# A change to a kernel

A Trainium2 kernel in raw Bass. Each change is traced through the code before it is run; then its result is given, and at the end why.

## The inputs

From the reference program:

~~~python
D_MODEL = 1024
BATCH = 1
SEQ = 1024
DEPTH = 2
DEC_BATCH = 8
DEC_SEQ = 4
PAST_LEN = 256
PAGE_SIZE = 128
N_MIXERS = 2
N_CONV_LAYERS = (DEPTH + 1) // 2
N_ATTN_LAYERS = DEPTH // 2
N_HEADS = 16
HEAD_DIM = D_MODEL // N_HEADS
CONV_WIDTH = 3
D_FF = 2816
Q_BLOCK = 128
NORM_EPS = 1e-6
SB_BIAS_MEAN = -6.0
kernel_name = "hybrid_shortconv_stickbreaking_convffn_step"
_drawn_inputs = setup_inputs
def setup_inputs(seed: int = 0) -> dict:
    key = jax.random.key(seed)
    ks = jax.random.split(key, 24)
    n_pages = PAST_LEN // PAGE_SIZE
    n_used = DEC_BATCH * n_pages
    n_pool = (5 * n_used + 3) // 4
    nrm = jax.random.normal
    f32 = jnp.float32
    d, w = D_MODEL, CONV_WIDTH
    perm = jax.random.permutation(ks[0], n_pool)[:n_used]
    page_table = perm.reshape(DEC_BATCH, n_pages).astype(jnp.int32)
    return {
        "x_prompt": nrm(ks[1], (BATCH, SEQ, d), f32),
        "x_sample": nrm(ks[2], (DEC_BATCH, DEC_SEQ, d), f32),
        "cache_k": nrm(ks[3], (N_ATTN_LAYERS, n_pool, PAGE_SIZE, N_HEADS, HEAD_DIM), f32),
        "cache_v": nrm(ks[4], (N_ATTN_LAYERS, n_pool, PAGE_SIZE, N_HEADS, HEAD_DIM), f32),
        "state_conv": nrm(ks[5], (N_CONV_LAYERS, DEC_BATCH, w - 1, d), f32),
        "state_ffn": nrm(ks[6], (DEPTH, DEC_BATCH, w - 1, D_FF), f32),
        "page_table": page_table,
        "norm_mix": 1.0 + 0.02 * nrm(ks[7], (DEPTH, d), f32),
        "norm_ffn": 1.0 + 0.02 * nrm(ks[8], (DEPTH, d), f32),
        "norm_final": 1.0 + 0.02 * nrm(ks[9], (d,), f32),
        "w_sc_in": nrm(ks[10], (N_CONV_LAYERS, d, 3 * d), f32) * d ** -0.5,
        "w_sc_dw": nrm(ks[11], (N_CONV_LAYERS, w, d), f32) * w ** -0.5,
        "w_sc_out": nrm(ks[12], (N_CONV_LAYERS, d, d), f32) * d ** -0.5,
        "w_qkv": nrm(ks[13], (N_ATTN_LAYERS, d, 3 * d), f32) * d ** -0.5,
        "w_o": nrm(ks[14], (N_ATTN_LAYERS, d, d), f32) * d ** -0.5,
        "sb_bias": SB_BIAS_MEAN + 0.5 * nrm(ks[19], (N_ATTN_LAYERS, N_HEADS), f32),
        "w_ffn_up": nrm(ks[15], (DEPTH, d, 2 * D_FF), f32) * d ** -0.5,
        "w_ffn_dw": nrm(ks[16], (DEPTH, w, D_FF), f32) * w ** -0.5,
        "b_ffn_dw": 0.01 * nrm(ks[17], (DEPTH, D_FF), f32),
        "w_ffn_down": nrm(ks[18], (DEPTH, D_FF, d), f32) * D_FF ** -0.5,
    }
def setup_inputs(seed=0):
    import zlib
    import numpy as np
    out = dict(_drawn_inputs(seed))
    spreads = {}
    factors = {'norm_final': 8.123,
     'sb_bias': 29.728,
     'b_ffn_dw': 8.0,
     'cache_k': 8.0,
     'cache_v': 8.0,
     'w_o': 8.0}
    for name, (base, spread) in spreads.items():
        noise = np.random.default_rng([zlib.crc32(name.encode()), seed]).standard_normal(out[name].shape)
        drawn = base * np.exp(spread * noise) if base else spread * noise
        out[name] = __import__('jax').numpy.asarray(drawn.astype(out[name].dtype))
    for name, factor in factors.items():
        out[name] = (out[name] * factor).astype(out[name].dtype)
    return out
~~~

## The kernel

This version passes the check below. Parts that the changes do not touch are left out, as marked.

~~~python
import concourse.bass as bass
from concourse import mybir
from contextlib import ExitStack
P = 128
D = 1024
KC = D // P
SEQ = 1024
NB, NT = 8, 4
NS = NB * NT
T = SEQ + NS
TJ = 3
TW = T // TJ
# ... lines 13 to 16 left out
PAGES, PG = 2, 128
PAST = PAGES * PG
EPS = 1e-6
MASKED = -1e30
N_SC_IN, N_SC_OUT, N_FFN, N_QKV, N_WO = 3 * KC, KC, 3 * FC, 3 * KC, KC
# ... lines 22 to 24 left out
T_QKV = T_FFN0 + N_FFN
T_WO = T_QKV + N_QKV
T_FFN1 = T_WO + N_WO
N_TILES = T_FFN1 + N_FFN
RAW, SPLIT = 2, 3
# ... lines 30 to 63 left out
RING, QUAD_BANK, MEAN_BANK = 6, 6, 7
WARM = 9
RING_BANK = [3, 4, 5, 0, 1, 2]
FIRST_BANK = RING_BANK + [0, 1, 2]
# ... lines 68 to 74 left out
STEPS = QT
# ... lines 76 to 79 left out
CHUNKS = 3 * TJ
PER_HEAD = 2 * STEPS
# ... lines 82 to 104 left out
def build(nc, x_in, weights, taps_sc, taps_ffn, state_sc, state_ffn, gains, bias_heads, bias_rows,
          cache_k, cache_v, pages, mask_new, ident_in, ident_b_in,
# ... lines 107 to 109 left out
    ds = bass.ds
    ctx = ExitStack()
    with ctx:
# ... lines 113 to 116 left out
        top = [base]
        def at(offset, name, shape, dt):
            return nc.alloc_sbuf_tensor_at(name, shape, dt, offset=offset)
        def size(shape, dt):
            n = 1
            for d in shape[1:]:
                n *= d
            return -(-n * (2 if dt == bf16 else 4) // 32) * 32
        def sb(name, shape, dt=f32):
            t = at(top[0], name, shape, dt)
            top[0] += size(shape, dt)
            assert top[0] <= base + arena, name
            return t
        x = sb("x", [P, KC, T])
        h_at = top[0]
# ... lines 132 to 137 stand in the diff
        mean = sb("mean", [P, P])
        ident = sb("ident", [P, P])
        ident_b = sb("ident_b", [P, P], bf16)
        new_b = sb("new_b", [P, NB // 2, NS], bf16)
        gain = sb("gain", [P, 5, KC])
        tap_sc = sb("tap_sc", [P, KC, CW + 1])
        tap_ffn = sb("tap_ffn", [P, 2 * FC, CW + 1])
        st_sc = sb("st_sc", [P, KC, NB, CW - 1])
        st_ffn = sb("st_ffn", [P, 2 * FC, NB, CW - 1])
        new_sc = sb("new_sc", [P, KC, (1 + NB) * (CW - 1)])
# ... lines 148 to 153 left out
        page_row = sb("page_row", [1, NB * PAGES], i32)
        rstd = sb("rstd", [P, T])
        overlay = top[0]
        mixed = sb("mixed", [P, KC, T])
        after_mixed = top[0]
        ext = [sb(f"ext{n}", [P, T + CW - 1]) for n in range(2)]
        smp = [sb(f"smp{n}", [P, NB, CW - 1 + NT]) for n in range(2)]
        y = [sb(f"y{n}", [P, T]) for n in range(2)]
        square = [sb(f"square{n}", [P, T]) for n in range(2)]
        total = sb("total", [P, T])
        c_gate = [sb(f"c_gate{n}", [P, T]) for n in range(2)]
        new_ffn = sb("new_ffn", [P, FC, (1 + NB) * (CW - 1)])
        rstd2 = total
        quad = sb("quad", [P, TW])
        after_ffn = top[0]
        top[0] = overlay
        a_hi = sb("a_hi", [P, 2, 2, T], f32r)
        a_lo = sb("a_lo", [P, 2, 2, T], f32r)
        assert top[0] == after_mixed
        q_s = sb("q_s", [P, KC, NS])
# ... lines 174 to 179 stand in the diff
        v_t = sb("v_t", [P, T])
        v_rows = sb("v_rows", [P, QT, P])
        w_second = [sb(f"w_second{h}", [P, 4, P]) for h in range(2)]
        sample_at = top[0]
        top[0] = base
        beta = [[sb(f"beta{n}{h}", [P, SEQ]) for h in range(2)] for n in range(2)]
        keep = [sb(f"keep{h}", [P, SEQ]) for h in range(2)]
        prod = sb("prod", [P, SEQ + 1])
        w_first = [sb(f"w_first{h}", [P, 4, P]) for h in range(2)]
        assert top[0] <= h_at
# ... lines 190 to 203 stand in the diff
        out = [bank[0], bank[1]]
        spare = bank[2]
        def result(s):
            return out[s][:, :, 0:TW]
        score = [out[1][:, 0:2, :].rearrange("p a b -> p (a b)"), spare[:, :, :].rearrange("p a b -> p (a b)")]
        def wide(t):
            return t.rearrange("p (a b) -> p a b", a=TJ)
# ... lines 211 to 215 left out
        attended = out[0][:, 1, :]
# ... lines 217 to 221 left out
        sample_bank = out[0][:, 0, :]
        def page_k(n):
            return pages_at[n // 2][:, :, 2 * PG * (n % 2):2 * PG * (n % 2) + 2 * PG]
# ... lines 225 to 230 left out
        def sem(name):
            return ctx.enter_context(nc.semaphore(name))
        raw_loaded = [sem(f"raw_loaded{n}") for n in range(RAW)]
        w_high = sem("w_high")
        w_split = sem("w_split")
# ... lines 236 to 266 left out
        lin_taken = sem("lin_taken")
# ... lines 268 to 270 left out
        k_stored = sem("k_stored")
# ... lines 272 to 291 left out
        v_ready = sem("v_ready")
        scored = sem("scored")
        beta_done = sem("beta_done")
        keep_done = sem("keep_done")
        scanned = sem("scanned")
        weighed = sem("weighed")
        turn_done = sem("turn_done")
        first_copied = sem("first_copied")
        second_copied = sem("second_copied")
        pv_done = sem("pv_done")
        page_k_in = [sem(f"page_k_in{n}") for n in range(4)]
        page_v_in = [sem(f"page_v_in{n}") for n in range(4)]
        page_ids = sem("page_ids")
        s_set = sem("s_set")
        s_scored = sem("s_scored")
        s_beta = sem("s_beta")
        s_keep = sem("s_keep")
        s_scan = sem("s_scan")
        s_weighed = sem("s_weighed")
        s_turned = sem("s_turned")
        s_wt = sem("s_wt")
        s_full = sem("s_full")
        s_vturned = sem("s_vturned")
        s_vnew = sem("s_vnew")
# ... lines 316 to 319 left out
        def store_y(engine, half):
            for j in range(TJ):
                for q in (half, half + 2):
# ... lines 323 to 330 left out
        def _(sp):
            def load_tile(n, slot):
                sp.wait_ge(w_split, n + 1)
                sp.dma_start(raw[slot][:, :], weights[ds(n, 1), :, :].rearrange("o p n -> p (o n)")).then_inc(raw_loaded[slot], 16)
            sp.sem_inc(w_split, RAW)
            load_tile(0, 0)
            for f in range(1, KC, 2):
                sp.dma_start(x[:, f, tokens(0)], x_in[f, :, tokens(0)]).then_inc(x_loaded[f], 16)
            for j in range(1, TJ):
                for g in range(2):
                    rows = slice(g * KC // 2, (g + 1) * KC // 2)
                    sp.dma_start(x[:, rows, tokens(j)],
                                 x_in[rows, :, tokens(j)].rearrange("f p t -> p f t")).then_inc(x_rest[j - 1][g], 16)
                if j == 1:
                    load_tile(1, 1)
            sp.dma_start(tap_sc[:, :, :], taps_sc).then_inc(consts, 16)
            sp.dma_start(st_sc[:, :, :, :], state_sc).then_inc(state_loaded, 16)
            sp.dma_start(page_row[:, :], pages).then_inc(page_ids, 16)
            sp.dma_start(tap_ffn[:, :, :], taps_ffn).then_inc(consts, 16)
            sp.dma_start(ident[:, :], ident_in).then_inc(consts, 16)
            sp.dma_start(ident_b[:, :], ident_b_in).then_inc(consts, 16)
            for n in range(2, UNROLL):
                load_tile(n, n % RAW)
            sp.dma_start(new_b[:, :, :], mask_new).then_inc(consts, 16)
            sp.dma_start(bias_h[:, 0, :], bias_heads).then_inc(consts, 16)
            sp.dma_start(bias_r[:, 0:1], bias_rows).then_inc(consts, 16)
            sp.dma_start(st_ffn[:, :, :, :], state_ffn).then_inc(state_loaded, 16)
            early = T_WO - 2
            assert early % UNROLL == 0
            with sp.Fori(1, early // UNROLL) as i:
                for u in range(UNROLL):
                    load_tile(i * UNROLL + u, u % RAW)
            sp.wait_ge(page_ids, 16)
            def page(n, g):
                return sp.value_load(page_row[0:1, n * PAGES + g:n * PAGES + g + 1],
                                     min_val=0, max_val=cache_k.shape[0] - 1)
# ... lines 367 to 394 stand in the diff
                sp.dma_start(x[:, f, :], x_spill[f, :, :]).then_inc(x_back, 16)
            load_tile(T_WO + 3, (T_WO + 3) % RAW)
            early = T_WO + 4
            rest = N_TILES - early
            with sp.Fori(0, rest // UNROLL) as i:
                for u in range(UNROLL):
                    load_tile(i * UNROLL + (early + u), u % RAW)
            for n in range(rest - rest % UNROLL, rest):
                load_tile(early + n, n % RAW)
            store_y(sp, 0)
        @block.gpsimd
        def _(pool):
            def split_tile(n, slot, ring, nth):
# ... lines 408 to 412 left out
                nc.gpsimd.tensor_tensor(w_lo[ring][:, :], raw[slot][:, :], w_hi[ring][:, :].bitcast(f32),
                                        ALU.subtract).then_inc(w_split, 1)
            pool.sem_inc(w_used, SPLIT - 1)
            pool.wait_ge(raw_loaded[0], 16)
            for half in range(2):
                cols = slice(half * D // 2, (half + 1) * D // 2)
                nc.gpsimd.tensor_copy(w_hi[0][:, cols], raw[0][:, cols]).then_inc(first_high, 1)
                pool.wait_ge(first_high, half + 1)
                nc.gpsimd.tensor_tensor(w_lo[0][:, cols], raw[0][:, cols], w_hi[0][:, cols].bitcast(f32),
                                        ALU.subtract).then_inc(w_split if half else first_half, 1)
            pool.wait_ge(w_split, RAW + 1)
            pool.wait_ge(second_low, 1)
            pool.sem_inc(w_split, 1)
            pool.sem_inc(w_high, 2)
            for n in range(2, UNROLL):
                split_tile(n, n % RAW, n % SPLIT, n // RAW + 1)
            with pool.Fori(1, N_TILES // UNROLL) as i:
                for u in range(UNROLL):
                    split_tile(i * UNROLL + u, u % RAW, u % SPLIT, i * (UNROLL // RAW) + (u // RAW + 1))
            for n in range(N_TILES - N_TILES % UNROLL, N_TILES):
                split_tile(n, n % RAW, n % SPLIT, n // RAW + 1)
# ... lines 434 to 440 left out
        def _(pe):
            def three(o, w, c0, hi, lo, first, last, counts=False):
                mm = nc.tensor.matmul(o, w_hi[w][:, c0:c0 + P], hi, start=first, stop=False)
                if counts:
                    mm.then_inc(w_used, 1)
# ... lines 446 to 456 left out
            def linear(tile, ring, s, fill, midway=None):
                pe.wait_ge(w_split, tile + (RAW + 1))
                pe.wait_ge(taken[s], fill + 1)
                for k in range(KC):
                    for j in range(TJ):
                        mm = three(out[s][:, j, 0:TW], ring, k * P, h_hi[:, k, tokens(j)],
# ... lines 463 to 465 left out
                mm.then_inc(full[s], 1)
            def first_linear(tile, s, fill, h_base):
                pe.wait_ge(w_split, tile + (RAW + 1))
                pe.wait_ge(taken[s], fill + 1)
                for j in range(TJ):
                    for k in range(KC):
                        pe.wait_ge(h_ready, h_base + j * KC + k + 1)
                        mm = three(out[s][:, j, 0:TW], tile % SPLIT, k * P, h_hi[:, k, tokens(j)],
                                   h_lo[:, k, tokens(j)], k == 0, k == KC - 1, k == j == 0)
                mm.then_inc(full[s], 1)
            def opening_tile():
                pe.wait_ge(taken[1], FREE["sc_in"][1] + 1)
                for j in range(TJ):
                    for k in range(KC + 1):
                        o = out[1][:, j, 0:TW]
                        if k < KC:
# ... lines 482 to 484 left out
                            mm = nc.tensor.matmul(o, w_hi[0][:, k * P:k * P + P], h_hi[:, k, tokens(j)], start=k == 0, stop=False)
                            if j == k == 0:
                                mm.then_inc(w_used, 1)
                        if k:
# ... lines 489 to 493 left out
                            if j == 0 and k == KC // 2 + 1:
                                pe.wait_ge(w_split, RAW + 1)
                            mm = nc.tensor.matmul(o, w_lo[0][:, c0:c0 + P], h_hi[:, k - 1, tokens(j)], start=False, stop=k == KC)
                mm.then_inc(full[1], 1)
            def second_tile():
                pe.wait_ge(second_high, 1)
                pe.wait_ge(taken[0], FREE["sc_in"][0] + 1)
                for j in range(TJ):
                    mm = nc.tensor.matmul(out[0][:, j, 0:TW], w_hi[1][:, 0:P], h_hi[:, 0, tokens(j)], start=True, stop=False)
                    if j == 0:
                        mm.then_inc(w_used, 1)
# ... lines 505 to 508 left out
                for k in range(1, KC):
                    for j in range(TJ):
                        mm = three(out[0][:, j, 0:TW], 1, k * P, h_hi[:, k, tokens(j)],
# ... lines 512 to 516 left out
                mm.then_inc(full[0], 1)
            def last_linear(tile, s, fill):
                pe.wait_ge(w_split, tile + (RAW + 1))
                pe.wait_ge(taken[s], fill + 1)
                for j in range(TJ):
                    for k in range(KC):
                        mm = three(out[s][:, j, 0:TW], tile % SPLIT, k * P, h_hi[:, k, tokens(j)],
                                   h_lo[:, k, tokens(j)], k == 0, k == KC - 1, k == j == 0)
                    mm.then_inc(block_full, 1)
# ... lines 526 to 545 left out
            def down(tile, ring0, k0, name, trip, slot, group, early_release):
# ... lines 547 to 550 left out
                for f, kk in order:
                    s = (k0 + f + 1) % 2
                    if f == 0:
                        pe.wait_ge(w_split, tile + (RAW + 1 + kk))
# ... lines 555 to 557 left out
                    for j in range(TJ):
                        mm = three(out[s][:, j, 0:TW], (ring0 + kk) % SPLIT, f * P,
# ... lines 560 to 562 left out
                    if kk == 1:
                        mm.then_inc(full[s], 1)
            def last_down(tile, name_after, group, base, nth, mean_after):
                def half(c, kk):
# ... lines 567 to 569 left out
                pe.wait_ge(w_split, tile + (RAW + 1))
# ... lines 571 to 575 left out
                pe.wait_ge(w_split, tile + (RAW + 2))
                pe.wait_ge(a_ready, group * 2 + 4)
                for c in range(BLOCKS):
# ... lines 579 to 585 left out
                    half(c, 1).then_inc(block_full, 1)
# ... lines 587 to 591 left out
            def sum_four(nth, n):
# ... lines 593 to 595 left out
                for g in range(4):
                    mm = nc.tensor.matmul(projected(QUAD_BANK)[32 * g:32 * g + 32, :], mean[:, 0:32], square_of(nth, 4 * n + g),
                                          start=n % 2 == 0, stop=n % 2 == 1, skip_group_check=True)
                mm.then_inc(quads, 1)
# ... lines 600 to 640 left out
            def scores(count, s, par):
                i, width = TILE[s], WIDTH[s]
                pe.wait_ge(keep_done, count(PER_HEAD, 2 * s + 2))
                for n0 in range(0, width, 512):
                    n1 = min(n0 + 512, width)
                    for h in range(2):
                        rows = slice(DH * h, DH * h + DH)
                        mm = nc.tensor.matmul(score[h][:, n0:n1], q_t[par][rows, i * P:(i + 1) * P],
                                         k_t[par][rows, n0:n1], start=True, stop=True)
                        if n1 == width:
                            mm.then_inc(scored, 1)
            def project(count, n, bank_n, chunks=range(KC), h_base=None):
                w, j = n // TJ, n % TJ
                ring = (T_QKV + w) % SPLIT
                for k in chunks:
                    if k == 0 and j == 0:
                        pe.wait_ge(w_split, count(3, T_QKV + w + (RAW + 1)))
                    if h_base is not None:
                        pe.wait_ge(h_ready, h_base + j * KC + k + 1)
                    o = late if bank_n is None else projected(bank_n)
                    mm = three(o, ring, k * P, h_hi[:, k, j * TW:(j + 1) * TW],
                               h_lo[:, k, j * TW:(j + 1) * TW], k == 0, k == KC - 1, (j, k) == USED_AT[w])
                    if k == KC - 1:
                        mm.then_inc(lin_full, 1)
            def turn(count, s, u):
                for h in range(2):
                    if u == 0:
                        pe.wait_ge(weighed, count(PER_HEAD, 2 * s + h + 2))
                    if u == 1:
                        pe.wait_ge(first_copied, count(PER_HEAD, 2 * s + h + 1 + FIRST_0))
                    elif s == 0:
                        pe.wait_ge(v_ready, count(2, 2))
                    elif WIDE[s - 1]:
                        pe.wait_ge(second_copied, count(PER_SECOND, second_done(s - 1) - 1 + h))
                    else:
                        pe.wait_ge(first_copied, count(PER_HEAD, 2 * (s - 1) + h + 1 + FIRST_0))
                    for b in blocks(s, u):
                        mm = nc.tensor.transpose(turned_to(s, h, 4 * P)[:, (b - 4 * u) * P:(b - 4 * u + 1) * P],
                                                 beta[s % 2][h][:, b * P:(b + 1) * P], ident[:, :])
                    mm.then_inc(turn_done, 1)
            def turn_v(count):
                pe.wait_ge(lin_taken, count(CHUNKS, CHUNKS))
                pe.wait_ge(first_copied, count(PER_HEAD, FIRST_0))
                for b in range(QT):
                    mm = nc.tensor.transpose(turned[b // 4][:, b % 4 * P:(b % 4 + 1) * P],
                                             v_t[:, b * P:(b + 1) * P], ident[:, :])
                mm.then_inc(v_turned, 1)
            def values(count, s, u, new_values=False):
                i = TILE[s]
                if u == 0:
                    pe.wait_ge(first_copied, count(PER_HEAD, 2 * s + 2 + FIRST_0))
                    if new_values and s == 0:
                        pe.wait_ge(s_vnew, 2)
                    if s == 0:
                        pe.wait_ge(att_out, count(2, OUT_0))
                    elif s == 4:
# ... lines 697 to 700 left out
                for b in blocks(s, u):
                    for h in range(2):
                        cols = slice(DH * h, DH * h + DH)
                        mm = nc.tensor.matmul(attended[cols, i % 4 * P:(i % 4 + 1) * P], v_rows[:, b, cols],
                                              w[h][:, b - 4 * u, :], start=b == 0, stop=b == i)
                mm.then_inc(pv_done, 1)
            def attend(count, after, par):
                for s in range(STEPS):
                    if s + 1 < STEPS:
                        scores(count, s + 1, par)
                    else:
                        pe.wait_ge(lin_taken, after(CHUNKS, 2 * TJ))
# ... lines 713 to 717 left out
                    if ahead:
                        pe.wait_ge(lin_taken, after(CHUNKS, s))
# ... lines 720 to 723 left out
                    elif WIDE[s]:
                        if not ahead:
                            pe.wait_ge(lin_taken, after(CHUNKS, s))
# ... lines 727 to 729 left out
                    else:
                        pe.wait_ge(lin_taken, after(CHUNKS, s))
# ... lines 732 to 736 left out
            for n in range(CHUNKS):
                if n < RING:
                    pe.wait_ge(block_taken, TAKEN_FFN0 + BLOCKS - RING + n + 1)
                else:
                    pe.wait_ge(lin_taken, n - TJ + 1)
                project(first, n, FIRST_BANK[n], h_base=H_QKV if n < TJ else None)
                if n == 0:
                    fold_mean(2, 1)
                    pair_of_sums(2, 2)
                if n == 1:
                    fold_mean(2, 2)
                if n == 2 * TJ:
                    pe.wait_ge(lin_taken, 2 * TJ)
# ... lines 750 to 767 stand in the diff
                for cc in range(KC // 2):
# ... lines 769 to 776 stand in the diff
                        for g in range(2):
                            c, r = cc + g * KC // 2, 64 * b + 32 * g
                            nc.tensor.matmul(sample_bank[r:r + 32, PAST:PAST + NS], q_rows[:, c * P + r:c * P + r + 32],
                                             k_s[:, c, :], start=cc == 0, stop=False, skip_group_check=True)
                nc.tensor.matmul(sample_bank[:, PAST:PAST + NS], ident_b[:, :], new_b[:, bp, :], start=False,
                                 stop=True, skip_group_check=True).then_inc(s_scored, 1)
            def sample_turn(bp):
                pe.wait_ge(s_weighed, bp + 1)
                for g in range(PAGES):
                    nc.tensor.transpose(sample_bank[:, g * P:(g + 1) * P], beta_s[:, g * P:(g + 1) * P], ident[:, :])
                nc.tensor.transpose(sample_bank[0:NS, PAST:PAST + P], beta_s[:, PAST:PAST + NS],
                                    ident[:, :]).then_inc(s_turned, 1)
            def sample_values(bp):
                pe.wait_ge(s_wt, bp + 1)
                for r in range(0, P, 32):
                    g = r // 32 % 2
                    nc.tensor.matmul(sample_bank[r:r + 32, :], w_ts[0:NS, PAGES, r:r + 32],
                                     v_new[:, 512 * g:512 * g + 512], start=True, stop=False, skip_group_check=True)
                for b in range(2):
                    pe.wait_ge(page_v_in[2 * (bp % 2) + b], (bp // 2 + 1) * 32)
                for page in range(PAGES):
                    for r in range(0, P, 32):
                        b, g = r // 64, r // 32 % 2
                        mm = nc.tensor.matmul(sample_bank[r:r + 32, :], w_ts[:, page, r:r + 32],
                                              page_v(2 * (bp % 2) + b, page)[:, g, :], start=False,
                                              stop=page == PAGES - 1, skip_group_check=True)
                mm.then_inc(s_full, 1)
            def sample_out(bp):
                pe.wait_ge(s_o_rows, bp + 1)
                for cc in range(KC // 2):
                    mm = nc.tensor.transpose(sample_bank[:, cc * P:(cc + 1) * P], o_rows[:, cc * P:(cc + 1) * P], ident[:, :])
                mm.then_inc(s_o_turned, 1)
            def attend_last(count):
                for s in range(STEPS):
                    bp = s // 2
# ... lines 812 to 819 stand in the diff
                        sample_turn(bp)
                    elif s:
                        sample_out(bp - 1)
# ... lines 823 to 830 stand in the diff
                sample_out(NB // 2 - 1)
            attend_last(pair_count(KC - 1))
            tiles_of("wo", T_WO, H_WO)
            ffn(1)
            sum_four(4, QUADS - 1)
            fold_mean(4, 2)
        @block.scalar
        def _(act):
            def act_op(o, i, func=ACT.Copy, **kw):
                return nc.scalar.activation(o, i, func, **kw)
# ... lines 841 to 844 left out
            def high(nth, f, j):
                act_op(h_hi[:, f, tokens(j)], x[:, f, tokens(j)], scale=gain[:, nth, f:f + 1]).then_inc(h_high, 1)
            def square_block(nth, f, j, nth_square):
                if nth_square >= 2:
                    act.wait_ge(summed, SUM_BASE[nth] + nth_square - 1)
                act_op(square[f % 2][:, tokens(j)], x[:, f, tokens(j)], ACT.Square).then_inc(squared, 1)
            def square_in_ring(nth, c):
                if c >= SQUARE_RING:
                    act.wait_ge(quads, QUADS * (nth // 2) + (c - SQUARE_RING) // 4 + 1)
                act_op(square_of(nth, c), x[:, c % KC, tokens(c // KC)], ACT.Square).then_inc(squared, 1)
            def copy_sums(nth, j):
# ... lines 856 to 858 left out
                act_op(quad[:, :], projected(QUAD_BANK)).then_inc(quad_copied, 1)
            def root(nth, j, n):
                act.wait_ge(mean_full, TJ * nth + j + 1)
                act_op(total[:, tokens(j)], projected(n), ACT.Sqrt, bias=eps[:, 0:1]).then_inc(root_made, 1)
# ... lines 863 to 865 left out
            def copy_gate(m):
# ... lines 867 to 870 left out
                act_op(wide(c_gate[n][:, :]), result(s)).then_inc(taken[s], 1)
            def first_norm():
                act.preload_act_table(ACT.Sqrt)
                for j in range(TJ):
# ... lines 875 to 877 left out
                    if j == 1:
                        act.wait_ge(raw_loaded[1], 16)
                        act_op(w_hi[1][:, :], raw[1][:, :]).then_inc(second_high, 1)
# ... lines 881 to 890 left out
            def norm_of_projection(nth, name, base):
                act.preload_act_table(ACT.Sqrt)
                for f in range(KC - 1):
# ... lines 894 to 897 left out
                    act_op(square[f % 2][:, :], x[:, f, :], ACT.Square).then_inc(squared, 1)
# ... lines 899 to 919 left out
            def final_norm():
                act.preload_act_table(ACT.Sqrt)
                for c in range(BLOCKS):
# ... lines 923 to 925 left out
                    if f >= Y_BY_DVE[j]:
                        act_op(y_rows[:, f, tokens(j)], x[:, f, tokens(j)], scale=gain[:, 4, f:f + 1]).then_inc(y_gained, 1)
# ... lines 928 to 933 left out
            def split_mixed(ready, begun=0):
                for j in range(TJ):
                    for f in range(begun if j == 0 else 0, KC):
                        ready(f, j)
                        act_op(h_hi[:, f, tokens(j)], mixed[:, f, tokens(j)]).then_inc(h_high, 1)
            def split_early(chunks):
                act.wait_ge(s_scored, NB // 2)
                for f in chunks:
                    act_op(h_hi[:, f, tokens(0)], mixed[:, f, tokens(0)]).then_inc(h_high, 1)
            def samples(m, par, states, kept):
                tokens = ext[par][:, CW - 1 + SEQ:CW - 1 + T].rearrange("p (b t) -> p b t", t=NT)
                act_op(smp[par][:, :, CW - 1:], tokens).then_inc(smp_full, 1)
                act_op(smp[par][:, :, 0:CW - 1], states).then_inc(smp_full, 1)
                act_op(kept[:, 0:CW - 1], ext[par][:, SEQ:SEQ + CW - 1]).then_inc(smp_full, 1)
                act_op(kept[:, CW - 1:].rearrange("p (b t) -> p b t", t=CW - 1),
                       tokens[:, :, NT - CW + 1:]).then_inc(smp_full, 1)
            def ffn_chunk(m, par, chunk, layer, k, trip, slot, group):
# ... lines 951 to 959 left out
                act_op(y[par][:, :], y[par][:, :], ACT.Silu, bias=bias_now[par][:, :]).then_inc(silued, 1)
# ... lines 961 to 964 left out
                act_op(a_hi[:, slot, par, :], y[par][:, :]).then_inc(a_high, 1)
# ... lines 966 to 983 left out
            act_op(bias_h[:, 1, :], bias_h[:, 0, :], scale=-1.0).then_inc(negated, 1)
            act_op(bias_r[:, 1:2], bias_r[:, 0:1], scale=-1.0).then_inc(negated, 1)
# ... lines 986 to 994 left out
            def mixed_ready(f, j):
                if f == 0:
                    act.wait_ge(block_full, B_SC_IN + j + 1)
                elif f == KC - 1:
# ... lines 999 to 1009 left out
            def new_tokens(count, dst, src, copied):
                act_op(dst[:, ds(count(1, 0), 1), :].rearrange("p o t -> p (o t)"), src[:, SEQ:T]).then_inc(copied, 1)
            def bias_of(count, par):
                act_op(bias_pair[par][:, :, :], bias_h[:, :, ds(count(2, 0), 2)]).then_inc(pair_bias_set, 1)
                act.wait_ge(pair_bias_set, count(1, 1))
            def store_k(count, par):
                act.wait_ge(lin_taken, count(CHUNKS, TJ))
                act.dma_start(k_out[ds(count(1, 0), 1), :, :].rearrange("o p t -> p (o t)"),
                              k_t[par][:, :]).then_inc(k_stored, 16)
                new_tokens(count, k_s, k_t[par], k_copied)
            def keep_q(count, par):
                act.wait_ge(lin_taken, count(CHUNKS, 2 * TJ))
                new_tokens(count, q_s, q_t[par], q_copied)
            def store_v(count):
                act.wait_ge(lin_taken, count(CHUNKS, CHUNKS))
                act.dma_start(v_out[ds(count(1, 0), 1), :, :].rearrange("o p t -> p (o t)"),
                              v_t[:, :]).then_inc(v_stored, 16)
                new_tokens(count, v_s, v_t, v_copied)
            def sigmoids(count, s, par, heads=range(2)):
                for h in heads:
                    width = WIDTH[s]
                    act.wait_ge(scored, count(PER_HEAD, 2 * s + h + 1))
                    before = s - 2
                    act.wait_ge(turn_done, count(PER_TURN, turns(before, int(WIDE[before]), h) + TURN_0))
                    act_op(beta[s % 2][h][:, 0:width], score[h][:, 0:width], ACT.Sigmoid,
                           bias=bias_pair[par][:, 0, h:h + 1]).then_inc(beta_done, 1)
                    act.wait_ge(scanned, count(PER_HEAD, 2 * s + h + 1))
                    act_op(keep[h][:, 0:width], score[h][:, 0:width], ACT.Sigmoid, scale=-1.0,
                           bias=bias_pair[par][:, 1, h:h + 1]).then_inc(keep_done, 1)
            def copy_first(count, s):
                n = len(blocks(s, 0))
                act.wait_ge(pv_done, count(PER_VALUES, values_done(s - 1, 0) + VALUES_0))
                for h in range(2):
                    act.wait_ge(turn_done, count(PER_TURN, turns(s, 0, 1 if s == STEPS - 1 else h) + TURN_0))
                    act_op(w_first[h][:, 0:n, :].rearrange("p a b -> p (a b)"),
                           turned_to(s, h, n * P)).then_inc(first_copied, 1)
            def copy_second(count, s):
                n = len(blocks(s, 1))
                act.wait_ge(pv_done, count(PER_VALUES, values_done(s - 1 if s else 3 - STEPS, 1) + VALUES_0))
                for h in range(2):
                    act.wait_ge(turn_done, count(PER_TURN, turns(s, 1, h) + TURN_0))
                    act_op(w_second[h][:, 0:n, :].rearrange("p a b -> p (a b)"),
                           turned[h][:, 0:n * P]).then_inc(second_copied, 1)
            def take_attended(count, s, u, half):
                act.wait_ge(pv_done, count(PER_VALUES, values_done(s, u) + VALUES_0))
                act_op(mixed[:, ds(count(1, 0), 1), 512 * half:512 * half + 512].rearrange("p o t -> p (o t)"),
                       attended).then_inc(att_out, 1)
            def attend(count, after, par):
                for s in range(STEPS):
# ... lines 1059 to 1064 left out
                    else:
                        if s + 1 < STEPS:
                            sigmoids(count, s + 1, par)
                        elif after is not None:
# ... lines 1069 to 1083 left out
            first = pair_count(0)
            store_k(first, 0)
            keep_q(first, 0)
            bias_of(first, 0)
            act.wait_ge(x_spilled, 16 * KC)
            sigmoids(first, 0, 0)
            with act.Fori(0, (KC - 2) // 2) as i:
# ... lines 1091 to 1100 stand in the diff
                    act.wait_ge(s_turned, bp)
                z = sample_bank[:, 0:PAST + NS]
                act_op(beta_s[:, :], z, ACT.Sigmoid, bias=bias_r[:, 0:1]).then_inc(s_beta, 1)
                act_op(keep_s[:, :], z, ACT.Sigmoid, scale=-1.0, bias=bias_r[:, 1:2]).then_inc(s_keep, 1)
            def sample_copy(bp):
                act.wait_ge(s_turned, bp + 1)
                if bp:
                    act.wait_ge(s_full, bp)
                act_op(w_ts[:, 0:PAGES, :].rearrange("p a b -> p (a b)"), sample_bank[:, 0:PAST])
                act_op(w_ts[0:NS, PAGES, :], sample_bank[0:NS, PAST:PAST + P]).then_inc(s_wt, 1)
            def sample_rows(bp):
                act.wait_ge(s_full, bp + 1)
                if bp:
                    act.wait_ge(s_o_turned, bp)
                act_op(o_rows[:, :], sample_bank).then_inc(s_o_rows, 1)
            def attend_last(count):
                for s in range(STEPS):
                    bp = s // 2
                    if s == 0:
                        store_v(count)
                    elif WIDE[s - 1]:
                        copy_second(count, s - 1)
# ... lines 1123 to 1129 stand in the diff
                        split_early(range(3))
# ... lines 1131 to 1136 stand in the diff
                        sample_rows(bp)
                    else:
                        sample_sigmoids(bp)
                take_attended(count, STEPS - 1, 0, 0)
            attend_last(pair_count(KC - 1))
            def attended_all(f, j):
                if j == 0:
                    act.wait_ge(att_out, 2 * KC + OUT_0)
                elif f == 0 and j == 1:
                    act.wait_ge(s_full, NB // 2)
                elif f == 0:
                    act.wait_ge(s_out, NB // 2)
# ... lines 1149 to 1155 left out
            act.wait_ge(k_stored, 16 * KC + 16)
            act.wait_ge(v_stored, 16 * KC)
        @block.vector
        def _(dve):
# ... lines 1160 to 1164 left out
            dve.sem_inc(k_stored, 16)
# ... lines 1166 to 1173 left out
            V.memset(mean[:, :], 1.0 / D).then_inc(made, 1)
# ... lines 1175 to 1319 left out
            V.tensor_copy(edge[:, SEQ - P:SEQ], ident[:, :]).then_inc(edge_set, 1)
# ... lines 1321 to 1361 left out
            def take(count, n, par, reuse):
                j = n % TJ
                block = slice(j * TW, (j + 1) * TW)
                if reuse is not None and n == 0:
                    dve.wait_ge(k_stored, reuse(16, 16))
# ... lines 1367 to 1372 left out
                bank_n = 0 if reuse is not None else FIRST_BANK[n]
                o = late if reuse is not None and n == CHUNKS - 1 else projected(bank_n)
                dve.wait_ge(lin_full, count(CHUNKS, n + 1))
                if n // TJ == 1:
                    V.scalar_tensor_tensor(q_t[par][:, block], projected(bank_n), DH ** -0.5, rstd[:, block],
                                           ALU.mult, ALU.mult).then_inc(lin_taken, 1)
                else:
                    dst = k_t[par] if n < TJ else v_t
                    V.tensor_tensor(dst[:, block], o, rstd[:, block], ALU.mult).then_inc(lin_taken, 1)
            def copy_v(count):
                dve.wait_ge(v_turned, count(1, 1))
                for n in range(2):
                    V.tensor_copy(v_rows[:, 4 * n:4 * n + 4, :].rearrange("p a b -> p (a b)"),
                                  turned[n]).then_inc(v_ready, 1)
            def weigh(count, s, h):
                n, width, w = 2 * s + h, WIDTH[s], beta[s % 2][h]
                dve.wait_ge(beta_done, count(PER_HEAD, n + 1))
                dve.wait_ge(keep_done, count(PER_HEAD, n + 3))
                dve.wait_ge(weighed, count(PER_HEAD, n + 1))
                V.tensor_tensor_scan(prod[:, SEQ - 1:SEQ - width:-1], keep[h][:, width - 1:0:-1],
                                     edge[:, SEQ - 1:SEQ - width:-1], 0.0, ALU.mult, ALU.add).then_inc(scanned, 1)
                dve.wait_ge(scanned, count(PER_HEAD, n + 3))
                V.tensor_tensor(w[:, 0:width], w[:, 0:width], prod[:, SEQ - width + 1:SEQ + 1],
                                ALU.mult).then_inc(weighed, 1)
            def attend(count, after, par, clear=False):
                for s in range(STEPS):
                    if s:
                        take(after, s - 1, 1 - par, count)
                    if s == 0:
                        copy_v(count)
                    if s == 5 and clear:
                        V.memset(q_rows[:, :], 0.0).then_inc(made, 1)
# ... lines 1405 to 1420 left out
            for n in range(2, CHUNKS - 2):
# ... lines 1422 to 1426 left out
            for n in range(CHUNKS - 2, CHUNKS):
# ... lines 1428 to 1433 left out
            def sample_q(bp):
                if bp:
                    dve.wait_ge(s_scored, bp)
                else:
                    dve.wait_ge(q_copied, KC + 1)
                for h in range(2):
                    rows = slice(DH * h, DH * h + DH)
                    o = q_rows[rows, :].rearrange("p (c r) -> p c r", c=KC)[:, :, 0:P]
# ... lines 1442 to 1445 left out
            def sample_weigh(bp):
# ... lines 1447 to 1450 left out
                n, back = PAST + NS, keep_s[:, PAST + NS - 1:0:-1]
                V.tensor_tensor_scan(prod_s[:, n - 1:0:-1], back, back, 1.0, ALU.mult, ALU.bypass).then_inc(s_scan, 1)
                dve.wait_ge(s_scan, bp + 1)
                V.tensor_tensor(beta_s[:, 0:n - 1], beta_s[:, 0:n - 1], prod_s[:, 1:n], ALU.mult).then_inc(s_weighed, 1)
            def sample_take(bp):
                dve.wait_ge(s_o_turned, bp + 1)
                for h in range(2):
                    rows = slice(DH * h, DH * h + DH)
                    o = mixed[rows, :, SEQ + bp * 2 * NT:SEQ + (bp + 1) * 2 * NT].rearrange("p (g c) (b t) -> p c b g t", g=2, b=2)
                    r = sample_bank[rows, :].rearrange("p (c b g r) -> p c b g r", c=KC // 2, b=2, g=2)
                    for c in range(KC // 2):
                        last = V.tensor_copy(o[:, c, :, :, :], r[:, c, :, :, 8 * c + 4 * h:8 * c + 4 * h + NT])
                last.then_inc(s_out, 1)
            def attend_last(count):
# ... lines 1465 to 1473 stand in the diff
                    if s + 1 < STEPS:
                        weigh(count, s + 1, 0)
                        weigh(count, s + 1, 1)
                    if s % 2 == 0:
                        sample_weigh(bp)
                split_mixed(H_WO, 0, range(KC - 1))
                sample_take(NB // 2 - 1)
# ... lines 1481 to 1486 left out
            dve.wait_ge(k_stored, 16 * KC + 16)
# ... lines 1488 to 1495 left out
def kernel(**inputs):
# ... lines 1497 to 1508 left out
    tokens = np.concatenate([a["x_prompt"].reshape(SEQ, D), a["x_sample"].reshape(NS, D)])
# ... lines 1510 to 1512 left out
    def ffn(layer):
        hidden = np.arange(FC)
        up = tiles(a["w_ffn_up"][layer], np.stack([hidden, FC + hidden], 1).ravel())
        down = a["w_ffn_down"][layer].reshape(FC, P, D)
# ... lines 1517 to 1524 left out
    taps_sc = np.concatenate([a["w_sc_dw"][0], np.zeros((1, D), np.float32)])
    taps_ffn = np.concatenate([a["w_ffn_dw"], a["b_ffn_dw"][:, None, :]], 1)
    bf16 = ml_dtypes.bfloat16
    row, new = np.arange(P)[:, None, None], np.arange(NS)[None, None, :]
    sample = 2 * np.arange(NB // 2)[None, :, None] + row // (P // 2)
    mask_new = np.where((new // NT == sample) & (new % NT < row % NT), 0.0, MASKED).astype(bf16)
    pool = a["cache_k"].shape[1]
    arrays = {
        "x_in": tokens.T.reshape(KC, P, T),
# ... lines 1534 to 1537 left out
        "state_ffn": by_features(a["state_ffn"]).transpose(0, 2, 1, 3, 4).reshape(P, 2 * FC, NB, CW - 1),
# ... lines 1539 to 1541 left out
        "cache_k": a["cache_k"][0].reshape(pool, PG, KC, P).transpose(0, 3, 2, 1),
        "cache_v": a["cache_v"][0].reshape(pool, PG, D),
        "pages": a["page_table"].reshape(1, NB * PAGES),
# ... lines 1545 to 1549 left out
    outs = {"y_out": (KC, P, T), "k_out": (KC, P, T), "v_out": (KC, P, T),
            "conv_out": (P, KC, (1 + NB) * (CW - 1)), "ffn_out": (2, P, FC, (1 + NB) * (CW - 1))}
# ... lines 1552 to 1557 left out
    def by_tokens(v):
        v = v.reshape(D, T).T
# ... lines 1560 to 1562 left out
    v_p, v_s = by_tokens(got["v_out"])
    def states(v):
        v = v.transpose(2, 1, 0).reshape((1 + NB) * (CW - 1), -1)
# ... lines 1566 to 1573 left out
~~~

## The check

Each version is built for the chip and then run in the instruction-level simulator with its race detector on. The run must end, and the outputs must be finite and agree with the reference within bounds. A version can fail by a data race, a semaphore race, a deadlock, NaN or inf, wrong values, a read of memory that it has not written, or a refusal by the build. The simulator fills memory that was never written with NaN and refuses most reads of bytes that still belong to an earlier tile.

## Change 1, to the kernel above

~~~diff
--- before.py
+++ after.py
@@ -132,6 +132,7 @@
         h_hi = sb("h_hi", [P, KC, T], f32r)
         h_lo = sb("h_lo", [P, KC, T], f32r)
         h_end = top[0]
+        raw_at = top[0]
         raw = [sb(f"raw{n}", [P, D]) for n in range(RAW)]
         w_hi = [sb(f"w_hi{n}", [P, D], f32r) for n in range(SPLIT)]
         w_lo = [sb(f"w_lo{n}", [P, D], f32r) for n in range(SPLIT)]
@@ -174,6 +175,11 @@
         k_s = sb("k_s", [P, KC, NS])
         v_s = sb("v_s", [P, KC, NS])
         after_s = top[0]
+        o_rows = sb("o_rows", [P, D // 2])
+        beta_s = sb("beta_s", [P, PAST + NS])
+        keep_s = sb("keep_s", [P, PAST + NS])
+        prod_s = sb("prod_s", [P, PAST + NS])
+        w_ts = sb("w_ts", [P, PAGES + 1, P])
         q_t_at = top[0]
         q_t = [sb(f"q_t{n}", [P, T]) for n in range(2)]
         k_t = [sb(f"k_t{n}", [P, T]) for n in range(2)]
@@ -190,14 +196,14 @@
         pages_at = [at(h_at, "pages_hi", [P, KC, T], f32), at(h_at + size([P, KC, T], f32), "pages_lo", [P, KC, T], f32)]
         top[0] = sample_at
         q_rows = sb("q_rows", [P, KC * (P + 2 * NT)])
-        v_new = at(q_t_at, "v_new", [NS, D], f32)
-        o_rows = sb("o_rows", [P, D // 2])
-        beta_s = sb("beta_s", [P, PAST + NS])
-        keep_s = sb("keep_s", [P, PAST + NS])
-        prod_s = sb("prod_s", [P, PAST + NS])
-        w_ts = sb("w_ts", [P, PAGES + 1, P])
         edge = sb("edge", [P, SEQ])
         assert top[0] - size([P, SEQ], f32) >= after_ffn
+        v_new = at(raw_at, "v_new", [NS, D], f32)
+        apart = [size([P, T], f32) * 2, after_s - (overlay + (KC - 1) * size([P, T], f32))]
+        first_at = [q_t_at, after_s - apart[1]]
+        first_k = [at(first_at[b], f"first_k{b}", [P, 2, apart[b] // 4], f32) for b in range(2)]
+        first_page = [[at(first_at[b] + g * apart[b], f"first_page{b}{g}", [P, KC, PG], f32) for g in range(PAGES)]
+                      for b in range(2)]
         y_rows = at(h_at, "y_rows", [P, KC, T], f32)
         x_spill = nc.dram_tensor("x_spill", (KC, P, T), f32, kind="Internal").ap()
         bank = [ctx.enter_context(nc.psum_tensor(f"bank{n}", [P, 3 if n < 2 else 2, 512], f32)) for n in range(3)]
@@ -367,28 +373,45 @@
             def round_ids(bp):
                 return [page(n, g) for n in (2 * bp, 2 * bp + 1) for g in range(PAGES)]
             first_ids = round_ids(0)
-            for n in range(early, T_WO + 3):
+            for n in range(early, T_WO + 2):
                 load_tile(n, n % RAW)
-            for bp in range(NB // 2):
-                ids = round_ids(bp) if bp else first_ids
-                if bp == 0:
-                    sp.wait_ge(lin_taken, CHUNKS * KC - 1)
-                if bp >= 2:
-                    sp.wait_ge(s_scored, bp - 1)
+            sp.wait_ge(lin_taken, CHUNKS * (KC - 1))
+            for b in (1, 0):
+                if b == 0:
+                    sp.wait_ge(scored, PER_HEAD * (KC - 1))
+                    sp.wait_ge(k_stored, 16 * KC + 16)
+                for g in range(PAGES):
+                    sp.dma_start(first_page[b][g][:, :, :],
+                                 cache_k[ds(first_ids[2 * b + g], 1), :, :, :].rearrange("o p c t -> p (o c) t")).then_inc(page_k_in[b], 16)
+            def load_keys(bp, ids):
                 for b in range(2):
                     n = 2 * (bp % 2) + b
                     for g in range(PAGES):
                         sp.dma_start(page_k(n)[:, :, g * PG:(g + 1) * PG],
                                      cache_k[ds(ids[2 * b + g], 1), :, :, :].rearrange("o p c t -> p (o c) t")).then_inc(page_k_in[n], 16)
-                if bp == 0:
-                    sp.wait_ge(lin_taken, CHUNKS * KC)
-                if bp >= 2:
-                    sp.wait_ge(s_full, bp - 1)
+            def load_values(bp, ids):
                 for b in range(2):
                     n = 2 * (bp % 2) + b
                     for g in range(PAGES):
                         sp.dma_start(page_v(n, g), cache_v[ds(ids[2 * b + g], 1), :, :].rearrange("o p (a n) -> p (o a) n", a=2)
                                      ).then_inc(page_v_in[n], 16)
+            second_ids = round_ids(1)
+            sp.wait_ge(lin_taken, CHUNKS * KC - 1)
+            load_keys(1, second_ids)
+            sp.wait_ge(lin_taken, CHUNKS * KC)
+            load_values(0, first_ids)
+            load_values(1, second_ids)
+            ids = round_ids(2)
+            load_keys(2, ids)
+            sp.wait_ge(s_full, 1)
+            load_values(2, ids)
+            ids = round_ids(3)
+            sp.wait_ge(s_scored, 2)
+            load_keys(3, ids)
+            sp.wait_ge(s_full, 2)
+            load_values(3, ids)
+            sp.wait_ge(s_full, NB // 2)
+            load_tile(T_WO + 2, (T_WO + 2) % RAW)
             sp.wait_ge(x_spilled, 16 * KC)
             sp.wait_ge(pv_done, PER_VALUES * KC + VALUES_0)
             for f in range(KC):
@@ -750,18 +773,19 @@
                     scores(first, 0, 0)
             for pair in range(KC - 1):
                 attend(pair_count(pair), pair_count(pair + 1), pair % 2)
-            def turn_new():
+            def turn_new(half):
                 pe.wait_ge(v_copied, KC)
                 pe.wait_ge(att_out, 2 * (KC - 1) + OUT_0)
-                for c in range(KC):
-                    to = (sample_bank, attended)[c // 4]
-                    mm = nc.tensor.transpose(to[0:NS, c % 4 * P:(c % 4 + 1) * P], v_s[:, c, :], ident[:, :])
+                if half:
+                    pe.wait_ge(s_vnew, half)
+                for c in range(KC // 2):
+                    mm = nc.tensor.transpose(attended[0:NS, c * P:(c + 1) * P], v_s[:, half * KC // 2 + c, :], ident[:, :])
                 mm.then_inc(s_vturned, 1)
             def sample_scores(bp):
                 if bp:
                     pe.wait_ge(s_out, bp)
                 else:
-                    pe.wait_ge(s_vnew, 1)
+                    pe.wait_ge(lin_taken, CHUNKS * KC)
                 pe.wait_ge(s_set, bp + 1)
                 for b in range(2):
                     pe.wait_ge(page_k_in[2 * (bp % 2) + b], (bp // 2 + 1) * 32)
@@ -769,8 +793,10 @@
                     for b in range(2):
                         for g in range(2):
                             c, r = cc + g * KC // 2, 64 * b + 32 * g
-                            nc.tensor.matmul(sample_bank[r:r + 32, 0:PAST], q_rows[:, c * P + r:c * P + r + 32],
-                                             page_k(2 * (bp % 2) + b)[:, c, :],
+                            z, k = sample_bank[r:r + 32, 0:PAST], page_k(2 * (bp % 2) + b)[:, c, :]
+                            if bp == 0:
+                                z, k = z.rearrange("p (g t) -> p g t", g=PAGES), first_k[b][:, :, c * PG:(c + 1) * PG]
+                            nc.tensor.matmul(z, q_rows[:, c * P + r:c * P + r + 32], k,
                                              start=cc == 0, stop=cc == KC // 2 - 1, skip_group_check=True)
                 for cc in range(KC // 2):
                     for b in range(2):
@@ -812,8 +838,9 @@
                     if s + 1 < STEPS:
                         scores(count, s + 1, 1)
                     if s == 0:
+                        sample_scores(0)
                         turn_v(count)
-                        turn_new()
+                        turn_new(0)
                     elif WIDE[s - 1]:
                         values(count, s - 1, 1)
                     if s % 2:
@@ -823,8 +850,10 @@
                     turn(count, s, 0)
                     if s % 2:
                         sample_values(bp)
+                    elif s:
+                        sample_scores(bp)
                     else:
-                        sample_scores(bp)
+                        turn_new(1)
                     values(count, s, 0, True)
                     if WIDE[s]:
                         turn(count, s, 1)
@@ -1091,10 +1120,10 @@
                 for q in range(2):
                     attend(pair_count(i, q), pair_count(i, q + 1), q)
             attend(pair_count(KC - 2), pair_count(KC - 1), 0)
-            def copy_new():
-                act.wait_ge(s_vturned, 1)
-                for n, bank_n in enumerate((sample_bank, attended)):
-                    act_op(v_new[:, 512 * n:512 * n + 512], bank_n[0:NS, :]).then_inc(s_vnew, 1)
+            def copy_new(half):
+                act.wait_ge(w_split, T_WO + RAW + 1)
+                act.wait_ge(s_vturned, half + 1)
+                act_op(v_new[:, 512 * half:512 * half + 512], attended[0:NS, :]).then_inc(s_vnew, 1)
             def sample_sigmoids(bp):
                 act.wait_ge(s_scored, bp + 1)
                 if bp:
@@ -1123,7 +1152,7 @@
                     if s + 1 < STEPS:
                         sigmoids(count, s + 1, 1)
                     if s == 0:
-                        copy_new()
+                        copy_new(0)
                     if s == 4:
                         take_attended(count, 3, 1, 1)
                     if s == STEPS - 1:
@@ -1131,6 +1160,8 @@
                     if s % 2:
                         sample_copy(bp)
                     copy_first(count, s)
+                    if s == 0:
+                        copy_new(1)
                     if s == STEPS - 1:
                         split_early(range(3, KC - 1))
                     if s % 2:
@@ -1465,9 +1496,9 @@
                 for s in range(STEPS):
                     bp = s // 2
                     if s == 0:
-                        copy_v(count)
                         dve.wait_ge(made, 6)
                         sample_q(0)
+                        copy_v(count)
                     elif s % 2 == 0:
                         sample_take(bp - 1)
                         sample_q(bp)
~~~

### Trace

1. Hunks in order.
- H1: records `raw_at`, the address of `raw[0]`.
- H2, H3: move `o_rows`, `beta_s`, `keep_s`, `prod_s`, `w_ts` to `after_s`; put `v_new` on `raw[0]`; add `first_k[b]` and `first_page[b][g]` at `q_t_at` and `after_s - apart[1]`.
- H4 (SP): round-0 keys go to `first_page`; page loads are unrolled; `load_tile(T_WO + 2)` is deferred behind `s_full`.
- H5 to H8 (PE): `turn_new(half)` writes only `attended`; `sample_scores(0)` moves to the front of s=0 and reads `first_k`; `turn_new(1)` takes its old place.
- H9 to H11 (ACT): `copy_new(half)`, called twice, with a wait on `w_split`.
- H12 (DVE): `sample_q(0)` moves ahead of `copy_v`.

2. Addresses. T=1056, so [P,T] is 4224 B. `mixed` spans overlay to overlay+33792 = `after_mixed`. `q_s`, `k_s`, `v_s` take 1024 B each, so `after_s` = overlay+36864.
- apart[1] = 36864 − 29568 = 7296. `first_page[1][0]` starts at overlay+29568, which is `mixed[:, 7]`, and its 4096 B fit inside that 4224 B row.
- `first_page[1][1]` covers `after_s` to +4096: `o_rows` (2048 B), `beta_s` (1152 B) and the first 896 B of `keep_s`.
- `first_k[1]` spans 14592 B but is read only at `c*PG:(c+1)*PG` ≤ 1024 elements per half, exactly the two pages.
- apart[0] = 8448, so `first_page[0][0]` lies on `q_t[0]` and `first_page[0][1]` on `k_t[0]`.
- `edge` is allocated after the same total as before (the five tensors moved, none grew), so its address and the assert are unchanged.

3. Is `first_page[1]` written over live bytes? SP waits `lin_taken >= CHUNKS*(KC-1)` = 63. `mixed[:, 7]` is written by `take_attended` of pair 7 at s=4 of `attend_last`. On ACT that follows `sample_sigmoids(0)`, which waits `s_scored >= 1`, so the key reads are finished. `beta_s` and `keep_s` are first written in that same `sample_sigmoids(0)`, and `o_rows` later. The older FFN occupants finished long before projection chunk 63 was taken.

4. Is `first_page[0]` written while pair 6 (par 0) still uses `q_t[0]` and `k_t[0]`?
- PE: `scored >= PER_HEAD*(KC-1)` = 112. Each `scores` adds 2, with 8 per pair, so 112 is the end of pair 6's scores.
- `k_out` store: `k_stored >= 144` = 16 initial plus 8 stores, which includes pair 6's.
- ACT `new_tokens` reads columns 1024:1056, bytes 4096 to 4224, outside the 4096 B page.
- DVE writes of `q_t[0]` and `k_t[0]` for pair 6 end before `lin_taken` = 63, already waited.

5. Can the `k_stored >= 144` wait block? It needs pair 7's K store, which needs `lin_taken >= 66`. That needs tile T_QKV+21 = T_WO−3, loaded before `early`. Tiles T_WO−2 to T_WO+1 are issued before the wait, so the rest of pair 7's projection also proceeds.

6. `v_new` on `raw[0]`. `early % UNROLL == 0` with slot `u % RAW` makes T_WO even, so tile T_WO sits in `raw[0]`. After tile n is split, `w_split` = RAW+n+1, so `act.wait_ge(w_split, T_WO + RAW + 1)` means the Pool has finished reading tile T_WO. That split depends on ring use of tile T_WO−3 or T_WO−2, both projected during pair 6. The next write into `raw[0]` is tile T_WO+2, now behind `s_full >= 4`, after the last `sample_values` read of `v_new`. PE needs that tile only in `tiles_of("wo")`, after `sample_out(3)`, so there is no cycle.

7. Moved `sample_scores(0)`. `sample_bank` is `out[0][:, 0, :]`, the bank that `take` reads (`bank_n = 0`). `lin_taken >= 72` covers all takes. The DVE reaches `sample_q(0)` before `copy_v`, so `s_set` does not depend on `turn_v`. `q_copied >= 9` comes from `keep_q` of pair 7; its call site in `attend` is left out. `k_s[:, 7]` is written by `store_k` before `keep_q` on ACT in the printed order. The operands are fp32 3-D moving [128,2,128] and output [32,2,128], 256 columns in one bank, which is legal.

8. `turn_new` and `copy_new`.
- PE s=0: scores(1), sample_scores(0), turn_v, turn_new(0), turn(0,0), turn_new(1), values(0,0), turn(0,1).
- ACT s=0: store_v, sigmoids(1), copy_new(0), copy_first(0), copy_new(1), sample_sigmoids(0).
- `turn_new(0)` waits `v_copied >= 8` and the last `att_out` of pair 6 before writing `attended`.
- `turn_new(1)` waits `s_vnew >= 1`, which `copy_new(0)` gives without needing anything later on PE.
- `values` waits `s_vnew >= 2` before overwriting `attended`.
- ACT reading bank 1 while PE works in other banks does not collide.
- Halves map to chunks 0–3 and 4–7, as before.

9. Page slots, write after read.
- Round 1 keys go to slots 2 and 3 (`pages_at[1]`, over `h_lo`) after `lin_taken >= 71`, the wait under which the old code wrote key pages.
- Round 2 keys go to slots 0 and 1, which round 0 no longer reads. Their only earlier occupant is `h_hi`, covered by `lin_taken >= 72`.
- Round 3 keys wait `s_scored >= 2`.
- Values wait `s_full` 1 and 2, as in the old code.
None of these overwrites a live buffer.

10. Semaphore counts on `page_k_in[0]` and `[1]`. Round 0 adds 2×16 and PE waits 32; round 2 adds 32 more and PE waits 64. The removed block held `if bp >= 2: sp.wait_ge(s_scored, bp - 1)`, which put round 2's increments after PE's wait at 32.
- New SP order: first_page DMAs, `wait lin_taken 71`, load_keys(1), `wait lin_taken 72`, values 0 and 1, `round_ids(2)`, `load_keys(2, ids)`.
- No wait on `s_scored`, `page_k_in` or anything derived from them precedes `load_keys(2)`.
- `lin_taken >= 72` comes from DVE takes of pair 7's projection, which do not depend on the page loads.
- So SP may issue round 2's four DMAs while `first_page[0]` is still in flight. Those DMAs are issued late, after `scored >= 112` at step 6 of pair 6, and PE has not necessarily passed `wait_ge(page_k_in[0], 32)`.

11. Does queue order save it? The Trainium skill, "DMA: Bandwidth & Descriptors", states that completion is not FIFO per issuing engine. It also states that two in-flight DMAs on one semaphore can fill a wait count before the earlier one has landed. The value 32 can therefore be met by a mix of round-0 and round-2 increments, and PE could then read `first_k` stale. `page_k_in[2]` and `[3]` keep their `s_scored >= 2` guard, and `page_v_in` keeps its `s_full` guards.

12. Weighing. Addresses, overlays, values and the PE/ACT handshakes close, and no deadlock appears. One fault remains, and it is structural: `load_keys(2)` increments `page_k_in[0]` and `[1]` with no order against PE's wait at 32. A data race on `first_k` would only follow from that ambiguous wait, so the semaphore race should be met first.

Verdict before the run: it fails with a semaphore race (chance of passing: 17 in 100).

### Result

The version read memory that it had not written, or went out of bounds.

~~~text
RuntimeError: Attempt to read data for sbuf tensor first_k0_126 (id: 84) accessed memory that's potentially conflicting with
  - first_page00_128 (line 119, 
~~~

## Trying a fix

The message refuses a read through `first_k0`, because its bytes belong to `first_page00`; the rest is cut. SP loads each round-0 page through `first_page[b][g]`, but PE's matmul in `sample_scores(0)` reads those addresses through `first_k[b]`, another tensor. Change 1 set this off by adding the two families and by the line `z, k = z.rearrange(...), first_k[b]...`; `first_k[1]` has the same slip. A repair must read a page through the handle that loaded it. Loading through `first_k` would keep one read spanning both pages and the tensors between them, so PE reads page by page. Each page's four-matmul chain must end before the next page's `start` clears its bank's written-bits. Separately, step 10's unordered increments are mended by SP waiting for round 0's 32.

~~~diff
--- before.py
+++ after.py
@@ -202,5 +202,4 @@
         apart = [size([P, T], f32) * 2, after_s - (overlay + (KC - 1) * size([P, T], f32))]
         first_at = [q_t_at, after_s - apart[1]]
-        first_k = [at(first_at[b], f"first_k{b}", [P, 2, apart[b] // 4], f32) for b in range(2)]
         first_page = [[at(first_at[b] + g * apart[b], f"first_page{b}{g}", [P, KC, PG], f32) for g in range(PAGES)]
                       for b in range(2)]
@@ -403,4 +402,6 @@
             load_values(1, second_ids)
             ids = round_ids(2)
+            for b in range(2):
+                sp.wait_ge(page_k_in[b], 32)
             load_keys(2, ids)
             sp.wait_ge(s_full, 1)
@@ -790,13 +791,14 @@
                 for b in range(2):
                     pe.wait_ge(page_k_in[2 * (bp % 2) + b], (bp // 2 + 1) * 32)
-                for cc in range(KC // 2):
-                    for b in range(2):
-                        for g in range(2):
-                            c, r = cc + g * KC // 2, 64 * b + 32 * g
-                            z, k = sample_bank[r:r + 32, 0:PAST], page_k(2 * (bp % 2) + b)[:, c, :]
-                            if bp == 0:
-                                z, k = z.rearrange("p (g t) -> p g t", g=PAGES), first_k[b][:, :, c * PG:(c + 1) * PG]
-                            nc.tensor.matmul(z, q_rows[:, c * P + r:c * P + r + 32], k,
-                                             start=cc == 0, stop=cc == KC // 2 - 1, skip_group_check=True)
+                for page in range(1 if bp else PAGES):
+                    for cc in range(KC // 2):
+                        for b in range(2):
+                            for g in range(2):
+                                c, r = cc + g * KC // 2, 64 * b + 32 * g
+                                z, k = sample_bank[r:r + 32, 0:PAST], page_k(2 * (bp % 2) + b)[:, c, :]
+                                if bp == 0:
+                                    z, k = sample_bank[r:r + 32, page * PG:(page + 1) * PG], first_page[b][page][:, c, :]
+                                nc.tensor.matmul(z, q_rows[:, c * P + r:c * P + r + 32], k,
+                                                 start=cc == 0, stop=cc == KC // 2 - 1, skip_group_check=True)
                 for cc in range(KC // 2):
                     for b in range(2):
~~~

Every round-0 key read now uses the tensor that its DMA wrote, and stays inside one page. The second page's `start` finds the first page's sums complete and clears only bits. SP's two waits at 32 depend only on DMAs already issued, so they add no cycle, and order round 2 after the counted increments. The remaining risk is a second fault hidden behind the refusal, in the overlays with `mixed`, `raw` or `q_t`, or in left-out lines; a pass is likelier. Chance of passing: 80 in 100.

The patched version passed the check.

The run confirms that the patched version passes; it was not run on a chip. It tested neither repair alone, so the two SP waits at 32 are not proven by it. The two waits cure the unordered increments, which a chip could meet; the reads through `first_page` touch the same bytes as before and only answer the simulator's refusal. Both keep the overlays and the early loads. Given up: round 0's key scores take 32 matmuls instead of 16. The reason "one read spanning both pages and the tensors between them" holds only for the distance from the first byte to the last: the pattern reads 128 columns per page and nothing between. No run shows that reading page by page was needed.

## Why change 1 failed

The deciding rule comes from the stated check and the message: the simulator refuses most reads of bytes that belong to another tensor, this matmul's among them. The older `pages_at` overlay escapes it because `page_k(n)` both writes and reads it. The addresses always matched, so the renaming only satisfies the checker. For the count, an uncounted increment is safe when ordered after the wait or after the increments that it counted.

The trace in hindsight. Step 2 went wrong: "`first_k[1]` spans 14592 B but is read only at `c*PG:(c+1)*PG` ≤ 1024 elements per half, exactly the two pages." The arithmetic holds, but the step never asked which line writes under the name `first_k`.

Step 1 already held both halves: "round-0 keys go to `first_page`" and "reads `first_k`". Step 7 passed the same operand on shape alone, "which is legal".

Step 12 is false in "One fault remains", in counting the overlays as closed, and in "the semaphore race should be met first". The name mismatch is met at the first matmul of `sample_scores(0)` on every schedule that reaches it, and in this run it came before any report on the wait of steps 10 and 11. Those two steps recount correctly; the patched version adds the order that they found missing, though no run reported its absence. Step 6 guessed at ring use in lines that are left out.

To carry over. Where a change lays two tensors over the same SBUF bytes, find for each name that is read the line that writes under that same name after the last write under any other. Matching addresses do not satisfy the simulator's ownership check.
